# A change to a kernel

A Trainium2 kernel in raw Bass. Each change is traced through the code before it is run; then its result is given, and at the end why.

## The inputs

From the reference program:

~~~python
D_MODEL = 1024
BATCH = 1
SEQ = 256
DEPTH = 1
SB_HEADS = 8
SB_HEAD_DIM = 64
SB_WIDTH = SB_HEADS * SB_HEAD_DIM
SB_BLOCK = 128
GLA_HEADS = 4
GLA_DK = 64
GLA_DV = 128
GLA_KW = GLA_HEADS * GLA_DK
GLA_VW = GLA_HEADS * GLA_DV
GLA_RANK = 16
GLA_TAU = 16.0
GLA_CHUNK = 64
D_FF = 2816
CONV_WIDTH = 3
EPS = 1e-6
IN_SIZES = (SB_WIDTH, SB_WIDTH, SB_WIDTH,
            GLA_KW, GLA_KW, GLA_VW, GLA_VW,
            GLA_RANK,
            D_MODEL, D_MODEL)
IN_TOTAL = sum(IN_SIZES)
D_POOL = D_MODEL // 2
POOL_WINDOWS = (2, 4, 8, 16)
N_POOL_GROUPS = len(POOL_WINDOWS)
POOL_GROUP_DIM = D_POOL // N_POOL_GROUPS
V_HEAD_DIM = 64
N_HEADS = (D_MODEL // 2) // V_HEAD_DIM
D_ATTN = N_HEADS * V_HEAD_DIM
D_MIX = D_POOL + D_ATTN
QK_NOPE_DIM = 64
QK_ROPE_DIM = 32
QK_DIM = QK_NOPE_DIM + QK_ROPE_DIM
Q_LORA_RANK = D_MODEL // 4
KV_LORA_RANK = D_MODEL // 8
ROPE_THETA = 10000.0
Q_BLOCK = 128
D_IN_PROJ = D_POOL + Q_LORA_RANK + KV_LORA_RANK + QK_ROPE_DIM
N_EXPERTS = 32
def setup_inputs(seed=0):
    out = dict(first_inputs(seed))
    for name, value in second_inputs(seed + 1).items():
        if name != "x":
            out[name + "_2"] = value
    return out
def setup_inputs(seed=0):
    import zlib
    import numpy as np
    out = dict(_drawn_inputs(seed))
    spreads = {}
    factors = {'b_gate': 2.955, 'conv_b': 3.005, 'b_gate_up_2': 8.0, 'b_down_2': 8.0, 'b_router_2': 3.091}
    for name, (base, spread) in spreads.items():
        noise = np.random.default_rng([zlib.crc32(name.encode()), seed]).standard_normal(out[name].shape)
        drawn = base * np.exp(spread * noise) if base else spread * noise
        out[name] = __import__('jax').numpy.asarray(drawn.astype(out[name].dtype))
    for name, factor in factors.items():
        out[name] = (out[name] * factor).astype(out[name].dtype)
    return out
~~~

## The kernel

This version passes the check below. Parts that the changes do not touch are left out, as marked.

~~~python
from contextlib import ExitStack
import numpy as np
import concourse.bass as bass
from concourse import mybir
from concourse.alu_op_type import AluOpType as ALU
F32 = mybir.dt.float32
F32R = mybir.dt.float32r
I32 = mybir.dt.int32
U32 = mybir.dt.uint32
ACT = mybir.ActivationFunctionType
X = mybir.AxisListType.X
P = 128
T = 256
NB = T // P
D = 1024
KT = D // P
EPS = 1e-6
SB_H, SB_D = 8, 64
GLA_H, GLA_DK, GLA_DV, CH = 4, 64, 128, 64
# ... lines 20 to 27 left out
E, TOPK, FE = 32, 4, 1024
SWIGLU_ALPHA, SWIGLU_LIMIT = 1.702, 7.0
SLOTS = 64
OVER = (T * TOPK) // (SLOTS + 1)
# ... lines 32 to 70 left out
class Results:
    def __init__(self, order, s, banks, first=0):
        self.at = {name: n for n, (name, _) in enumerate(order)}
        self.order, self.s, self.banks, self.first = order, s, banks, first
# ... lines 75 to 78 left out
    def drained(self, name):
        n = self.at[name]
        who = self.order[n][1]
        return drained_sem(self.s, who), sum(w == who for _, w in self.order[: n + 1])
    def room(self, name):
        n = self.at[name]
# ... lines 85 to 92 left out
    def __call__(self, ins):
        ins.then_inc(self.sem, 1)
        self.n += 1
        self.settle()
# ... lines 97 to 102 stand in the diff
    first = []
    for c, user in ((OFF_Q, "sbq1"), (OFF_K, "sbk1"), (OFF_V, "sbv1"), (OFF_GQK, "gk"), (OFF_GV, "gv1"),
                    (OFF_GR, "gr1"), *((OFF_GATE + 512 * n, f"gate{2 * n + 1}") for n in range(4))):
        first += [(cols(w["w_in"], c, 512, 4 * h), (4, 512), user) for h in range(2)]
    for n in range(2):
        first += [(cols(m, 512 * n, 512), (4, 512), f"y{4 * n + 3}") for m in (w["w_branch_sb"], w["w_branch_gla"])]
    for n in range(2):
        first += [(cols(w["w_out"], 512 * n, 512, 4 * h), (4, 512), f"wo{n}1") for h in range(2)]
    second = []
    for c, n, user in ((512, 416, "lat1"), (0, 512, "u1")):
        second += [(cols(w["w_in_2"], c, n, 4 * h), (4, n), user) for h in range(2)]
    second.append((cols(w["w_q_b_2"], 0, 768, 0, 2), (2, 768), "qq11"))
    second.append((w["w_kv_b_2"].rearrange("p (o n) -> p o n", o=1), (1, 1024), "kv11"))
    second.append((w["w_pool_2"].rearrange("g c d -> c g d"), (4, 128), "pm1"))
    for h in range(2):
        second += [(cols(w["w_out_2"], 512 * n, 512, 4 * h), (4, 512), f"p{'pa'[h]}{n}1") for n in range(2)]
# ... lines 119 to 140 left out
        self.nc, self.w, self.s, self.t, self.out, self.banks = nc, w, s, t, out, banks
# ... lines 142 to 149 left out
        banks = [ctx.enter_context(nc.psum_tensor(f"bank{n}", [P, 512], F32)) for n in range(8)]
        def into(stack):
            def new(name, shape, dtype=F32):
                return stack.enter_context(nc.sbuf_tensor(name, [P, *shape], dtype))
# ... lines 154 to 197 left out
def nth(m, o, per, add):
    return o * per + add if m is None else m * per + (o * per + add)
def expert_landed(g, e, slot):
    before = g.n_moe // RING if slot < RING else 0
# ... lines 202 to 210 left out
def sync_program(g, sp):
# ... lines 212 to 283 left out
    sp.wait_ge(s.msq_ready, NORM_AT["mla"] + 1)
# ... lines 285 to 314 left out
    with sp.Fori(STAGED - 1, E - 1) as m:
        last = last_job(m)
        for pair in range(PAIRS):
            sp.wait_ge(*pair_used(g, last, pair))
# ... lines 319 to 326 stand in the diff
ACT_SQUARES = dict(mix=1, ffn=2, end1=4, moe=5, end2=6)
NORM_AT = {name: n for n, (name, _) in enumerate(NORMS)}
NORM_N = dict(NORMS)
def gpsimd_program(g, pool):
    s, t = g.s, g.t
    step = Steps(pool, s.pool_step)
    def triangle(ap, op, sign, fill, n=P):
        step(pool.affine_select(out=ap, in_=ap, compare_op=op, fill=fill, base=0, pattern=[[sign, n]],
                                channel_multiplier=-sign))
    step(pool.memset(t.ident[:], 0.0))
    triangle(t.ident[:], ALU.not_equal, 1, 1.0)
# ... lines 338 to 342 left out
    def rsqrt(name):
        k, n = NORM_AT[name], NORM_N[name]
        pool.wait_ge(s.msq_ready, k + 1)
        pool.tensor_tensor(t.rstd[:, k, 0:n], t.msq[:, k, 0:n], t.neg_half[:, 0:n], ALU.pow).then_inc(s.rstd_ready, 1)
# ... lines 347 to 365 left out
    pool.tensor_tensor(t.w_router[:], t.w_router[:], spread(vec(t, "ffn_norm", 0, KT), E), ALU.mult).then_inc(s.gains, 1)
# ... lines 367 to 371 left out
    for q in range(2):
        rows = slice(CH * q, CH * q + CH)
# ... lines 374 to 394 left out
    pool.wait_ge(s.rstd_ready, NORM_AT["end1"] + 1)
# ... lines 396 to 444 left out
    with pool.Fori(0, STAGED - 1) as m:
        last = pool.value_load(t.job_last[0:1, bass.ds(m, 1)], min_val=0, max_val=E + OVER - 1)
        for pair in range(PAIRS):
            pool.wait_ge(s.staged[pair], m * 16 + 16)
            pool.wait_ge(*pair_used(g, last, pair))
            pool.sem_inc(s.place_free, 1)
            for q in range(4):
# ... lines 452 to 460 stand in the diff
    step = Steps(act, s.act_step)
    for b in range(NB):
        act.dma_start(t.h[:, b, :], w["x"][b * P:(b + 1) * P, :]).then_inc(s.x_in[b], 16)
    def square(name, sem, value, b=0, scratch=None):
        k = NORM_AT[name]
        act.wait_ge(sem, value)
        scratch = t.x_n[:, 0, :] if scratch is None else scratch
        act.activation(scratch, t.h[:, b, :], ACT.Square, accum_out=t.msq[:, k, b:b + 1]).then_inc(s.act_msq, 1)
# ... lines 469 to 472 left out
    square("mix", s.x_in[0], 16)
# ... lines 474 to 478 left out
    def take(r, name, dst, src, scale=1.0, fn=ACT.Copy):
        act.wait_ge(*r.filled(name))
        act.activation(dst, src, fn, scale=scale).then_inc(r.drained(name)[0], 1)
    def pair(r, name):
        return r.bank(name)[:].rearrange("p (k n) -> p k n", k=2)
    def w_hi(n):
# ... lines 485 to 488 left out
        act.activation(t.w_hi[:, n % HI, :], t.ring[:, n % RING, :], ACT.Copy).then_inc(s.w_rounded, 1)
# ... lines 490 to 492 left out
    act.dma_start(t.g_rows[:], w["row_norm_final_g"].to_broadcast([P, D])).then_inc(s.small_in, 16)
# ... lines 494 to 506 left out
    act.activation(t.w_ga_hl[:, 0], t.w_ga[:], ACT.Copy).then_inc(s.w_ga_rounded, 1)
# ... lines 508 to 511 left out
        step(act.activation(dst, dst, ACT.Exp, scale=-1.0))
        act.activation(dst, dst, ACT.Ln, bias=1.0).then_inc(done, 1)
    for half in range(2):
# ... lines 515 to 549 left out
    act.activation(t.dec_q[:], t.cum[:], ACT.Exp, scale=-1.0 / 16).then_inc(s.gla_exp, 1)
    act.activation(t.dec_k[:], t.cum[:], ACT.Exp, scale=1.0 / 16).then_inc(s.gla_exp, 1)
    act.activation(t.dec_e[:], t.dec_e[:], ACT.Exp, scale=1.0 / 16).then_inc(s.gla_exp, 1)
# ... lines 553 to 561 left out
    for n in range(2):
        act.wait_ge(*r1.filled(f"att{n}"))
        for q in range(2):
            rows = slice(CH * q, CH * q + CH)
# ... lines 566 to 575 left out
    def o_high(n):
        pair_of = slice(2 * n, 2 * n + 2)
        act.wait_ge(*r1.drained(f"o{n}"))
        act.activation(t.o_hi[:, pair_of, :], t.o_sb[:, pair_of, :], ACT.Copy).then_inc(s.o_rounded, 1)
    def gla_high(n):
        pair_of = slice(2 * n, 2 * n + 2)
        act.wait_ge(*r1.drained(f"ogt{n}"))
        act.activation(t.gla_hi[:, pair_of, :], t.o_glaT[:, pair_of, :], ACT.Copy).then_inc(s.o_rounded, 1)
    def y_turned_high(f):
        act.wait_ge(s.y_ready, f + 1)
        act.activation(t.y_hi_T[:, f, :], t.y_T[:, f, :], ACT.Copy).then_inc(s.y_rounded, 1)
# ... lines 587 to 613 left out
    def ffn_hi(kind, turns, i0):
        n = ffn_chunk(g, kind, i0)
        act.wait_ge(s.landed[n % RING], turns * 16 + 16 * (n // RING + 1))
        act.activation(t.ff_hi[:, n % RING, :], t.ring[:, n % RING, :], ACT.Copy).then_inc(s.ff_hi_done, 1)
    def ffn_step(i, q, turns, i0):
# ... lines 619 to 626 left out
        act.activation(t.u_hi[:, q], t.ff_u[:, q], ACT.Copy).then_inc(s.u_hi_done, 1)
    def h_high(h):
        for b in range(NB):
            act.wait_ge(*r1.drained(f"hT{b}{h}"))
            act.activation(h_part(t.h_hi, b, h), h_part(t.h_nT, b, h), ACT.Copy).then_inc(s.h_rounded, 1)
# ... lines 632 to 635 left out
    square("ffn", *r1.drained("wo10"), scratch=t.ff_u[:].rearrange("p q k n -> p (q k n)"))
# ... lines 637 to 644 left out
    for b in range(NB):
        square("end1", s.rows_added, 2 * b + 2, b, t.y_att[:].rearrange("p b n -> p (b n)"))
        if b == 0:
            act.wait_ge(s.act_msq, ACT_SQUARES["end1"] - 1)
    act.wait_ge(s.rstd_ready, NORM_AT["attn"] + 1)
    for b in range(NB):
        take(r2, f"lat{b}", t.lat[:, b, :], r2.bank(f"lat{b}")[:, 0:416],
             scale=t.rstd[:, NORM_AT["attn"], b:b + 1])
    act.wait_ge(*r2.filled("nT11"))
    act.wait_ge(s.h_gained, NB)
    for b in range(NB):
        act.activation(t.h[:, b, :], t.x_n[:, b, :], ACT.Copy,
                       scale=t.rstd[:, NORM_AT["end1"], b:b + 1]).then_inc(s.h_scaled, 1)
    act.dma_start(t.g_rows[:], w["row_g_final_2"].to_broadcast([P, D])).then_inc(s.end_in, 16)
# ... lines 659 to 661 left out
    for b in range(NB):
        for n in range(2):
# ... lines 664 to 667 left out
            act.activation(t.v_tok[:, b, hs, :], src[:, :, NOPE:], ACT.Copy).then_inc(r2.drained("kv00")[0], 1)
# ... lines 669 to 671 left out
    for n in range(2):
        act.wait_ge(*r2.filled(f"pm{n}"))
        for i in range(2):
            f = 2 * n + i
            act.activation(t.y_pool[:, f, :], pair(r2, f"pm{n}")[:, i, :], ACT.Identity, bias=t.pool_b2[:, f:f + 1],
                           scale=t.pool_g2[:, f:f + 1]).then_inc(s.pool_y, 1)
    for n in range(2):
        for i in range(2):
            f = 2 * n + i
            ins = act.activation(t.y_sq[:, f, :], pair(r2, f"pm{n}")[:, i, :], ACT.Square, bias=t.pool_b1[:, f:f + 1],
                                 scale=vec(t, "pool_scale", f))
# ... lines 683 to 685 left out
    def soft(h):
        for b in range(NB):
            cs = slice(0, P) if b == 0 else slice(P, 3 * P)
            act.wait_ge(s.row_max, h // 4 + 1)
            act.activation(t.score[:, h, cs], t.score[:, h, cs], ACT.Exp, bias=t.row_m[:, h, b:b + 1],
                           accum_out=t.row_l[:, h, b:b + 1]).then_inc(s.prob_ready, 1)
# ... lines 692 to 695 left out
    for c in range(2):
        slot, value = slot_use(g.n_second + 9 + c)
        act.wait_ge(s.landed[slot], value)
        act.activation(t.pa_hi[:, c, :], t.ring[:, slot, :], ACT.Copy).then_inc(s.pa_rounded, 1)
# ... lines 700 to 702 left out
    act.activation(t.bias_hl[:], t.bias_raw[:], ACT.Copy).then_inc(s.bias_hi, 1)
    for b in range(NB):
        take(r2, f"rT{b}0", t.h_T[:, 0:4, b * P:(b + 1) * P], r2.bank(f"rT{b}0")[:].rearrange("p (k n) -> p k n", k=4))
    square("moe", *r2.drained("pa10"))
    for b in range(NB):
        take(r2, f"rT{b}1", t.h_T[:, 4:8, b * P:(b + 1) * P], r2.bank(f"rT{b}1")[:].rearrange("p (k n) -> p k n", k=4))
    act.wait_ge(s.rstd_ready, NORM_AT["moe"] + 1)
    for b in range(NB):
        act.activation(t.h_n[:, b, :], t.h[:, b, :], ACT.Copy,
                       scale=t.rstd[:, NORM_AT["moe"], b:b + 1]).then_inc(s.h_ready, 1)
# ... lines 713 to 715 left out
    act.wait_ge(s.pos_turned, 1)
    act.activation(t.pos_T[0:E, :], g.banks[4][0:E, 0:T], ACT.Copy).then_inc(s.pos_T_ready, 1)
    def y_high(m, o):
        act.wait_ge(s.mix_ready, nth(m, o, 2, 2))
# ... lines 720 to 730 stand in the diff
            act.wait_ge(s.act_ready, nth(m, o, 1, 0))
        act.activation(t.sig[:], t.gate, ACT.Sigmoid, scale=SWIGLU_ALPHA).then_inc(s.sig_ready, 1)
    def turned_act(m, o):
        act.wait_ge(s.act_turned, nth(m, o, 1, 1))
        for q in range(2):
            act.activation(t.act_T[:, 2 * q:2 * q + 2, :],
# ... lines 737 to 749 stand in the diff
    with act.Fori(0, more) as m:
# ... lines 751 to 766 stand in the diff
def vector_program(g, dve):
    s, t, w, r1, r2 = g.s, g.t, g.w, g.r1, g.r2
    step = Steps(dve, s.dve_step)
    def mean_squares(name, parts):
        k = NORM_AT[name]
        for i, (src, scratch, n) in enumerate(parts):
            step(dve.tensor_tensor_reduce(scratch, src, src, 1.0, 0.0, ALU.mult, ALU.add, t.msq[:, k, i:i + 1]))
        finish_mean(name, [n for _, _, n in parts])
    def mean_squares_with_act(name):
        k = NORM_AT[name]
        step(dve.tensor_tensor_reduce(t.x_n[:, 1, :], t.h[:, 1, :], t.h[:, 1, :], 1.0, 0.0, ALU.mult, ALU.add,
                                      t.msq[:, k, 1:2]))
        dve.wait_ge(s.act_msq, ACT_SQUARES[name])
        finish_mean(name, [D] * NB)
    def finish_mean(name, widths):
        k, m = NORM_AT[name], len(widths)
        for n in sorted(set(widths)):
            cols = [i for i, x in enumerate(widths) if x == n]
# ... lines 785 to 789 left out
    def rstd(name, i):
        return t.rstd[:, NORM_AT[name], i:i + 1]
    def have_rstd(name):
        dve.wait_ge(s.rstd_ready, NORM_AT[name] + 1)
# ... lines 794 to 799 left out
    bank, done = out_of(r1, "vec")
    dve.tensor_copy(t.vec_T[:, 0:ROWS_A], bank[:, 0:ROWS_A]).then_inc(done, 1)
    have_rstd("mix")
    for b in range(NB):
        dve.tensor_scalar(t.x_n[:, b, :], t.h[:, b, :], rstd("mix", b), None, ALU.mult).then_inc(s.x_n_ready, 1)
    dve.wait_ge(*r1.drained("vec"))
    def turned(prefix, dst, gain, b, h):
        bank, done = out_of(r1, f"{prefix}{b}{h}")
        dve.tensor_tensor(dst[:, 4 * h:4 * h + 4, b * P:(b + 1) * P], bank[:].rearrange("p (k n) -> p k n", k=4),
                          spread(vec(t, gain, 4 * h, 4), P), ALU.mult).then_inc(done, 1)
# ... lines 810 to 813 left out
    for h in range(2):
        for b in range(NB):
            bank, _ = out_of(r1, f"xT{b}{h}")
            dve.tensor_tensor(h_part(t.x_hi, b, h), bank[:].rearrange("p (k n) -> p k n", k=4),
                              spread(vec(t, "norm_mix", 4 * h, 4), P), ALU.mult).then_inc(s.x_rounded, 1)
# ... lines 819 to 829 left out
    bank, done = out_of(r1, "vecb")
# ... lines 831 to 846 left out
        part = float(np.float32(two_pi if bits == 30 else np.floor(two_pi * 2.0 ** bits) / 2.0 ** bits))
        parts.append(part)
        two_pi -= part
    for part in parts:
        step(dve.scalar_tensor_tensor(out=sin_arg, in0=t.turns[:], scalar=-part, in1=sin_arg, op0=ALU.mult,
                                      op1=ALU.add))
# ... lines 853 to 866 left out
        bank, done = out_of(r1, f"sbv{b}")
        dve.tensor_copy(t.sb_v[:, b, :], bank[:]).then_inc(done, 1)
    def two(r, name):
        bank, done = out_of(r, name)
# ... lines 871 to 875 left out
        step(dve.scalar_tensor_tensor(out=t.sb_s[:, hs, :], in0=t.z[:, hs, :], scalar=0.0, in1=t.sb_l[:, hs, :],
                                      op0=ALU.max, op1=ALU.add))
# ... lines 878 to 892 left out
    bank, done = two(r1, "gq")
    dve.tensor_scalar(t.g_q[:], bank, GLA_DK ** -0.5, None, ALU.mult).then_inc(done, 1)
    bank, done = two(r1, "gk")
# ... lines 896 to 900 left out
        bank, done = out_of(r1, f"gv{b}")
        dve.tensor_copy(t.g_v[:, b, :], bank[:]).then_inc(done, 1)
    split_lo(12)
    bank, done = out_of(r1, "ga")
    dve.tensor_copy(t.ga_T[0:RANK, :], bank[0:RANK, 0:T]).then_inc(done, 1)
    split_lo(13)
    bank, done = two(r1, "al")
# ... lines 908 to 920 left out
        ins = dve.tensor_tensor(t.dec_e[:, k, :].rearrange("p (c n) -> p c n", n=CH), by_chunk, spread(ends, CH),
                                ALU.subtract)
# ... lines 923 to 936 left out
        bank, done = two(r1, f"o{n}")
# ... lines 938 to 941 left out
        step(dve.scalar_tensor_tensor(out=t.gr[:, f, :], in0=t.gr[:, f, :], scalar=vec(t, "gla_g", f),
                                      in1=t.gr_e[:, f, :], op0=ALU.mult, op1=ALU.mult))
    split_lo(19)
    for c in range(3):
# ... lines 946 to 949 left out
        for h in range(GLA_H):
            rows, k = slice(GLA_DK * (h % 2), GLA_DK * (h % 2) + GLA_DK), h // 2
# ... lines 952 to 985 left out
        bank, done = two(r1, f"ogt{n}")
# ... lines 987 to 999 left out
        bank, done = two(r1, f"y{f}")
# ... lines 1001 to 1014 left out
    def add_mixed(n, b):
        bank, done = out_of(r1, f"wo{n}{b}")
        cols = slice(512 * n, 512 * n + 512)
# ... lines 1018 to 1047 left out
    bank, done = out_of(r1, "rb1")
# ... lines 1049 to 1087 left out
        cols = slice(512 * n, 512 * n + 512)
# ... lines 1089 to 1095 left out
        bank, done = out_of(r2, f"nT{b}{h}")
# ... lines 1097 to 1121 left out
    bank, done = out_of(r2, "rb")
# ... lines 1123 to 1150 left out
        bank, done = two(r2, f"u{n}")
        dve.tensor_tensor(t.u_pad[:, 2 * n:2 * n + 2, 16:], bank,
                          t.token_scale[:].unsqueeze(1).to_broadcast([P, 2, T]), ALU.mult).then_inc(done, 1)
    bank, done = two(r2, "qlT")
    dve.tensor_tensor(t.ql_T[:], bank, spread(vec(t, "g_q_a", 0, 2), T), ALU.mult).then_inc(done, 1)
    bank, done = out_of(r2, "kvT")
# ... lines 1157 to 1169 left out
        bank, done = two(r2, f"qT{n}")
# ... lines 1171 to 1173 left out
        bank, done = out_of(r2, f"s{h}")
# ... lines 1175 to 1182 left out
    bank, done = out_of(r2, "pss")
# ... lines 1184 to 1189 left out
    def add_out(name, norm, n, b):
        cols = slice(512 * n, 512 * n + 512)
        bank, done = out_of(r2, f"{name}{n}{b}")
# ... lines 1193 to 1200 left out
        bank, done = out_of(r2, f"av{b}")
# ... lines 1202 to 1205 left out
        bank, done = out_of(r2, f"yt{b}")
# ... lines 1207 to 1209 left out
        bank, done = out_of(r2, f"yt{b}")
# ... lines 1211 to 1221 left out
    for n in range(2):
        for b in range(NB):
            add_out("pa", "mla", n, b)
            if n == 0:
                dve.wait_ge(s.bias_hi, 1)
                rows = slice(64 * b + 32, 64 * b + 64)
# ... lines 1228 to 1235 left out
        bank, done = out_of(r2, f"lg{b}")
# ... lines 1237 to 1251 left out
    bank, done = out_of(r2, "rk")
# ... lines 1253 to 1262 left out
    def weights(pos, gate):
        for b in range(NB):
            dve.tensor_scalar(t.mix_in[:, b, :], t.iota_s[:], pos(b), None, ALU.is_equal).then_inc(s.mix_in_ready, 1)
        dve.tensor_copy(t.gate_col[:], gate).then_inc(s.mix_in_ready, 1)
# ... lines 1267 to 1277 left out
    step(dve.scalar_tensor_tensor(out=t.over[0:E, :], in0=g.banks[5][0:E, 0:1], scalar=float(2 * SLOTS),
                                  in1=t.over[0:E, :], op0=ALU.is_gt, op1=ALU.add))
# ... lines 1280 to 1289 left out
        both = g.banks[6][:].rearrange("p (k n) -> p k n", k=KT // 2)
# ... lines 1291 to 1301 left out
    step(dve.scalar_tensor_tensor(out=t.job_sel[:], in0=t.iota_f[:], scalar=t.span[:, 1:2], in1=t.sel_tmp[:],
                                  op0=ALU.is_le, op1=ALU.mult))
# ... lines 1304 to 1317 left out
    def y_low(m, o):
        dve.wait_ge(s.y_hi_ready, nth(m, o, 1, 1))
        dve.scalar_tensor_tensor(out=t.y_lo[:], in0=g.banks[4][:], scalar=t.slot_gate[:, 0:1], in1=t.y_hi[:].bitcast(F32),
                                 op0=ALU.mult, op1=ALU.subtract).then_inc(s.y_ready_moe, 1)
    def job_weights(m, o):
        dve.wait_ge(s.weights_turned, nth(m, o, 1, 0))
        at = bass.ds(nth(m, o, 1, 0), 1)
        weights(lambda b: t.job_pos[:, b, at], t.job_gate[:, :, at].squeeze(2))
    def next_job(m, o):
        at, later = (bass.ds(nth(m, o, 1, n), 1) for n in range(2))
        dve.wait_ge(s.gathered, 1 if m is None else m + 3)
# ... lines 1329 to 1331 left out
        dve.tensor_scalar(t.bias_sel[:], t.bias_col[:], t.job_sel[:, at], None, ALU.mult).then_inc(s.bias_picked, 1)
    def add_combined(m, o, b):
        dve.wait_ge(s.added, nth(m, o, 4, 4))
        dve.wait_ge(s.combined, nth(m, o, 2, b + 3))
        for c in range(2):
            cols = slice(512 * c, 512 * c + 512)
            dve.tensor_tensor(t.h[:, b, cols], t.h[:, b, cols], g.banks[2 + c][:], ALU.add).then_inc(s.added, 1)
# ... lines 1339 to 1352 left out
    dve.sem_inc(s.added, 4)
# ... lines 1354 to 1357 left out
    dve.tensor_tensor(t.x_part[:], g.banks[6][:, 0:4 * SLOTS].rearrange("p (k n) -> p k n", k=4),
                      spread(t.gain_x[:, 4:8], SLOTS), ALU.mult).then_inc(s.x_parted, 1)
    swiglu(None, 0)
    take_x(None, 1)
    def add_base(m, q):
        b, cols = q // 2, slice(512 * (q % 2), 512 * (q % 2) + 512)
        dve.wait_ge(s.base_made, q + 1)
        dve.wait_ge(s.added, nth(m, 0, 4, 4 + 2 * (q % 3)))
        dve.tensor_tensor(t.h[:, b, cols], t.h[:, b, cols], g.banks[6][:], ALU.add).then_inc(s.base_added, 1)
    def turn(m, final=False, late=False):
# ... lines 1368 to 1371 left out
        if late:
            add_base(m, 0)
            dve.wait_ge(s.base_added, 1)
        if final:
            add_base(m, 3)
            dve.wait_ge(s.base_added, 4)
# ... lines 1378 to 1382 left out
        if not final:
            take_x(m, 2)
    more = dve.value_load(t.job_count[0:1, 0:1], min_val=E - 2, max_val=E + OVER - 2)
    with dve.Fori(0, more - 1) as m:
        turn(m)
# ... lines 1388 to 1412 stand in the diff
    def open_bank(r, name):
        room = r.room(name)
        if room is not None:
            pe.wait_ge(*room)
# ... lines 1417 to 1422 left out
    def turn_quarter(r, name, src, b, h):
        bank = open_bank(r, f"{name}{b}{h}")
        for k in range(4):
            f = 4 * h + k
            ins = pe.transpose(bank[:, k * P:(k + 1) * P], src[:, b, f * P:(f + 1) * P], t.ident[:])
        ins.then_inc(r.s.filled, 1)
    def project_T(r, names, weights, src, f0=0, ready=None):
# ... lines 1430 to 1439 left out
    def project(r, name, b, weights, src, c0, n, ready=None):
        bank = open_bank(r, name)
# ... lines 1442 to 1453 left out
    bank = open_bank(r1, "vec")
    pe.transpose(bank[:, 0:ROWS_A], t.vec_a[0:ROWS_A, :], t.ident[0:ROWS_A, 0:ROWS_A]).then_inc(s.filled, 1)
# ... lines 1456 to 1461 left out
    bank = open_bank(r1, "vecb")
# ... lines 1463 to 1465 left out
    pe.transpose(bank[:, 0:ROWS_B], t.vec_b[0:ROWS_B, :], t.ident[0:ROWS_B, 0:ROWS_B]).then_inc(s.filled, 1)
# ... lines 1467 to 1476 left out
        for half, part in order:
# ... lines 1478 to 1489 left out
    def split_rows(names, n):
        into = [open_bank(r1, name) for name in names]
        for half, part in WHOLE:
            wt, xt = split_inputs(n, half, part)
            for b in range(NB):
                for k in range(4):
                    ins = pe.matmul(into[b][:], xt[:, 4 * half + k, b * P:(b + 1) * P], wt[:, k, :],
                                    start=((half, part) == (0, 0) and k == 0), stop=((half, part) == (1, 2) and k == 3),
                                    skip_group_check=True)
# ... lines 1499 to 1511 left out
    def head_scores(h):
        bank = open_bank(r1, f"z{h}")
        rows = slice(SB_D * (h % 2), SB_D * (h % 2) + SB_D)
# ... lines 1515 to 1526 left out
    bank = open_bank(r1, "ga")
    for part in range(3):
# ... lines 1529 to 1537 left out
        bank = open_bank(r1, f"c{h}")
        sp = t.sb_s[:, h, :]
# ... lines 1540 to 1542 left out
    def sb_outputs(n):
        pe.wait_ge(s.sb_w, n + 1)
        bank = open_bank(r1, f"o{n}")
        for h in range(4 * n, 4 * n + 4):
            rows, c0 = slice(SB_D * (h % 2), SB_D * (h % 2) + SB_D), T * (h // 2 % 2)
# ... lines 1548 to 1558 left out
    bank = open_bank(r1, "kend")
# ... lines 1560 to 1569 left out
        bank = open_bank(r1, f"att{n}")
# ... lines 1571 to 1579 left out
        bank = open_bank(r1, f"ds{n}")
# ... lines 1581 to 1591 left out
    for b in range(NB):
        bank = open_bank(r1, f"og{b}")
        for k in range(2):
            for h in (2 * k, 2 * k + 1):
                ins = pe.matmul(bank[:, GLA_DV * h:GLA_DV * (h + 1)], t.att[:, 4 * (h % 2) + 2 * k + b, :],
                                t.g_v[:, b, GLA_DV * h:GLA_DV * (h + 1)], start=(h == 0), stop=False,
                                skip_group_check=True)
            for c in (2 * b, 2 * b + 1):
                if c > 0:
                    ins = pe.matmul(bank[chunk_rows(c), 2 * GLA_DV * k:2 * GLA_DV * (k + 1)],
                                    t.dec_q[:, k, CH * c:CH * c + CH],
                                    t.state[:, k, c - 1].rearrange("p h n -> p (h n)"), start=False, stop=(c % 2 == 1),
                                    skip_group_check=True)
        ins.then_inc(s.filled, 1)
    def branch(f, q):
# ... lines 1607 to 1609 left out
        bank = open_bank(r1, f"y{f}") if q == 0 else r1.bank(f"y{f}")
        cols = slice(P * (f % 4), P * (f % 4) + P)
        for part, (wt, xt) in enumerate(((w_hi, x_hi), (w_lo, x_hi), (w_hi, x_lo))):
# ... lines 1613 to 1627 left out
        bank = open_bank(r1, f"ogt{n}")
# ... lines 1629 to 1637 left out
    def mixed_out(col, blocks, n):
        into = [open_bank(r1, f"wo{col}{b}") for b in blocks]
        for half, part in ((0, 0), (0, 1), (1, 0), (1, 1), (0, 2), (1, 2)):
# ... lines 1641 to 1649 left out
            for bank, b in zip(into, blocks):
                for k in range(4):
                    ins = pe.matmul(bank[:], yt[:, 4 * half + k, b * P:(b + 1) * P], wt[:, k, :],
                                    start=((half, part) == (0, 0) and k == 0), stop=((half, part) == (1, 2) and k == 3),
                                    skip_group_check=True)
# ... lines 1655 to 1687 left out
        for part, (wt, ht) in enumerate(((w_hi, t.h_hi), (w_lo, t.h_hi), (w_hi, t.h_lo))):
# ... lines 1689 to 1699 left out
    def ffn_out(i, i0, q, b, c):
        w_hi, w_lo = ffn_parts("o", i, i0)
        end = i0 == FF_STEPS - 1
        for k in range(2):
            for part, (ut, wt) in enumerate(((t.u_hi, w_hi), (t.u_hi, w_lo), (t.u_lo, w_hi))):
                last = end and k == 1 and part == 2
                ins = pe.matmul(banks[2 * b + c][:], ut[:, q, k, b * P:(b + 1) * P],
                                wt[:, k, 512 * c:512 * c + 512], start=False, stop=last,
                                skip_group_check=not last)
# ... lines 1709 to 1715 left out
    bank = open_bank(r1, "rb1")
    for b in range(NB):
        ins = pe.matmul(bank[:, b * P:(b + 1) * P], t.ones[:], t.h_diag[:, b, :], start=True, stop=True)
# ... lines 1719 to 1743 left out
    bank = open_bank(r2, "lat0")
# ... lines 1745 to 1748 left out
        ins = pe.matmul(bank[:, 0:416], t.h_nT2[:, k, 0:P], wl[k][:, 0:416], start=(k == 0), stop=(k == KT - 1))
# ... lines 1750 to 1765 left out
    bank = open_bank(r2, "rb")
    for b in range(NB):
        ins = pe.matmul(bank[:, b * P:(b + 1) * P], t.ones[:], t.diag[:, b, :], start=True, stop=True)
# ... lines 1769 to 1772 left out
    bank = open_bank(r2, "qlT")
# ... lines 1774 to 1777 left out
    bank = open_bank(r2, "kvT")
    for b in range(NB):
        ins = pe.transpose(bank[:, b * P:(b + 1) * P], t.lat_n[:, b, QL:QL + KVL], t.ident[:])
# ... lines 1781 to 1793 left out
    def bias(m, o):
# ... lines 1795 to 1799 left out
        for c in range(2):
            for n in range(2):
                rows, cols = slice(SLOTS * n, SLOTS * n + SLOTS), slice(512 * c, 512 * c + 512)
                sel = t.bias_sel[rows, SLOTS * (1 - c):SLOTS * (1 - c) + 2 * SLOTS]
                ins = pe.matmul(banks[n][:], sel, t.bias_hl[rows, cols], start=(c == 0), stop=False,
                                skip_group_check=True)
# ... lines 1806 to 1826 left out
        bank = open_bank(r2, f"pm{m}")
# ... lines 1828 to 1834 left out
        bank = open_bank(r2, f"s{h}")
# ... lines 1836 to 1838 left out
    bank = open_bank(r2, "pss")
# ... lines 1840 to 1844 left out
    def project_out(name, src, c, b):
        at = n + 7 + 2 * "pa".index(name[1]) + c
# ... lines 1847 to 1855 left out
        bank = open_bank(r2, f"pt{h}")
# ... lines 1857 to 1861 left out
        bank = open_bank(r2, f"av{b}")
# ... lines 1863 to 1870 left out
        bank = open_bank(r2, f"yt{b}")
# ... lines 1872 to 1874 left out
    def attended_out(c, b):
        bank, slot = open_bank(r2, f"pa{c}{b}"), slot_use(n + 9 + c)[0]
# ... lines 1877 to 1879 left out
        y_hi, y_lo = ([m[:, k, b * P:(b + 1) * P] for k in range(4)] for m in (t.ya_hi, t.ya_lo))
# ... lines 1881 to 1896 left out
        bank = open_bank(r2, f"lg{b}") if h == 0 else r2.bank(f"lg{b}")
# ... lines 1898 to 1913 left out
    bank = open_bank(r2, "rk")
# ... lines 1915 to 1918 left out
        ins = pe.matmul(banks[5][0:E, 0:1], t.mask[:, b, :], t.ones[:, 0:1], start=(b == 0), stop=(b == 1))
# ... lines 1920 to 1923 left out
        ins = pe.transpose(banks[4][0:E, b * P:(b + 1) * P], t.pos_e[:, b, :], t.ident[:])
# ... lines 1925 to 1942 left out
    def gate_up(m, o, e, pair):
        if pair == 0:
            pe.wait_ge(s.x_ready, nth(m, o, 2, 2))
        if m is None:
            pe.wait_ge(*expert_landed(g, e, 2 * pair))
            pe.sem_inc(s.in_place[pair], 16)
        else:
            pe.wait_ge(s.in_place[pair], e * 16 + 16)
        for n in range(2):
            for i in range(2):
                c = 2 * pair + i
                for half in range(2):
                    rows, c0 = slice(SLOTS * half, SLOTS * half + SLOTS), FE * n + 512 * half
                    ins = pe.matmul(banks[n][rows, :], t.x_T[:, c, :], job_slot(g, c)[:, c0:c0 + 512], start=False,
                                    stop=(c == GU - 1), skip_group_check=True)
# ... lines 1958 to 1961 left out
    def turn_act(m, o):
        pe.wait_ge(s.act_ready, nth(m, o, 1, 1))
        if m is not None or o > 0:
            pe.wait_ge(s.act_T_ready, nth(m, o, 2, 0))
# ... lines 1966 to 1979 stand in the diff
        pe.wait_ge(s.y_ready_moe, nth(m, o, 1, 1))
        pe.wait_ge(s.added, nth(m, o, 4, 2 * b + 4))
        for part in (t.y_hi, t.y_lo):
            for c in range(2):
                rows = slice(SLOTS * c, SLOTS * c + SLOTS)
                ins = pe.matmul(banks[2 + c][:], t.spread[rows, b * P:(b + 1) * P], part[rows, :],
                                start=(part is t.y_hi), stop=(part is t.y_lo), skip_group_check=True)
        ins.then_inc(s.combined, 1)
    def down_bias(m, o, q):
        pe.wait_ge(s.b_down_in, 16)
        if q > 0:
            pe.wait_ge(s.base_added, q)
        if q == 0 or q == 3:
            pe.wait_ge(s.x_parted, nth(m, o, 1, 1))
# ... lines 1994 to 2009 stand in the diff
        for c in range(DN):
            if c < 2:
                pe.wait_ge(s.act_T_ready, nth(m, o, 2, c + 1))
            if c % 2 == 0:
                pe.wait_ge(*expert_landed(g, e, GU + c))
            for i in range(2):
                k = 2 * (c % 2) + i
                for half in range(2):
                    rows, c0 = slice(SLOTS * half, SLOTS * half + SLOTS), D * i + 512 * half
                    ins = pe.matmul(banks[4][rows, :], t.act_T[:, k, SLOTS * (c // 2):SLOTS * (c // 2) + SLOTS],
                                    job_slot(g, GU + c)[:, c0:c0 + 512], start=(c == 0 and i == 0),
                                    stop=(c == DN - 1 and i == 1), skip_group_check=True)
            ins.then_inc(s.d_used, 1)
    pe.sem_inc(s.combined, 2)
# ... lines 2024 to 2028 left out
        ins = pe.matmul(banks[5][:, n:n + 1], sums[0:E, :], t.over[0:E, :], start=True, stop=True)
    ins.then_inc(s.starts_made, 1)
    gate_up(None, 0, 0, 0)
    bank = open_bank(r2, "gT")
    pe.wait_ge(s.sel_ready, 1)
    pe.matmul(banks[3][0:1, 0:JOBS], t.part32[0:E, :], t.job_sel[0:E, :], start=True, stop=True)
    pe.matmul(banks[3][0:1, 64:64 + E], t.span[0:E, 1:2], t.ident[0:E, 0:E], start=True,
              stop=True).then_inc(s.order_made, 1)
    pe.wait_ge(s.gates_ready, 1)
    for b in range(NB):
        ins = pe.transpose(bank[0:E, b * P:(b + 1) * P], t.gate_e[:, b, :], t.ident[:])
# ... lines 2040 to 2042 left out
    pe.wait_ge(*r2.drained("gT"))
    for b in range(NB):
        toks, pos, gate = (slice(c0, c0 + n) for c0, n in ((b * P, P), (b * JOBS, JOBS), (128 + b * JOBS, JOBS)))
        pe.matmul(banks[4][:, pos], t.pos_T[0:E, toks], t.job_sel[0:E, :], start=True, stop=False)
# ... lines 2047 to 2053 stand in the diff
    gate_up(None, 0, 0, 3)
    gather(None, 1)
    turn_act(None, 0)
    bias(None, 1)
    pe.wait_ge(s.jobs_ready, 1)
    down(None, 0, 0)
    def job_turn(m, final=False, late=False):
# ... lines 2061 to 2064 left out
        if final:
            down_bias(m, 1, 3)
        gate_up(m, 1, e, 1)
        combine(m, 0, 0)
        if late:
            down_bias(m, 1, 1)
        gate_up(m, 1, e, 2)
# ... lines 2072 to 2079 stand in the diff
            gather(m, 2)
        turn_act(m, 1)
        if not final:
            bias(m, 2)
        down(m, 1, e)
    more = pe.value_load(t.job_count[0:1, 0:1], min_val=E - 2, max_val=E + OVER - 2)
    with pe.Fori(0, more - 1) as m:
        job_turn(m)
    job_turn(more - 1, late=True)
    job_turn(more, final=True)
    last_combine(more, 1)
class Semaphores:
    def __init__(self, new):
# ... lines 2093 to 2113 left out
        self.diag_ready = new("diag_ready")
        self.k_roped = new("k_roped")
        self.end_in = new("end_in")
        self.bias_in = new("bias_in")
        self.b_down_in = new("b_down_in")
        self.angles = new("angles")
        self.rope_ready = new("rope_ready")
        self.msq_ready = new("msq_ready")
        self.rows_ready = new("rows_ready")
        self.act_msq = new("act_msq")
        self.rstd_ready = new("rstd_ready")
        self.x_n_ready = new("x_n_ready")
        self.w_rounded = new("w_rounded")
        self.w_split = new("w_split")
        self.w_used = new("w_used")
        self.w_ga_rounded = new("w_ga_rounded")
        self.w_ga_split = new("w_ga_split")
# ... lines 2131 to 2449 left out
~~~

## The check

Each version is built for the chip and then run in the instruction-level simulator with its race detector on. The run must end, and the outputs must be finite and agree with the reference within bounds. A version can fail by a data race, a semaphore race, a deadlock, NaN or inf, wrong values, a read of memory that it has not written, or a refusal by the build. The simulator fills memory that was never written with NaN and refuses most reads of bytes that still belong to an earlier tile.

## Change 1, to the kernel above

~~~diff
--- before.py
+++ after.py
@@ -97,6 +97,7 @@
 def spread(ap, n):
     shape = [int(x) for x in ap.shape]
     return ap.unsqueeze(len(shape)).to_broadcast(shape + [n])
+LAST_BANK = {(0, 0): 6, (0, 1): 5, (1, 0): 2, (1, 1): 3}
 def front_chunks(w):
     def cols(m, c0, n, k0=0, kt=4):
         return m[k0 * P:(k0 + kt) * P, c0:c0 + n].rearrange("(k p) n -> p k n", p=P)
@@ -319,8 +320,8 @@
             sp.dma_start(pair_slot(g, pair), gate_up[m + 1, pair]).then_inc(s.in_place[pair], 16)
         for h in range(2):
             next_down(m, last, h)
-    sp.wait_ge(s.out_ready, 1)
-    sp.dma_start(g.out[P:2 * P, :], t.h[:, 1, :]).then_inc(s.stored, 16)
+    sp.wait_ge(s.out_ready, 2)
+    sp.dma_start(g.out[0:P, :], t.h[:, 0, :]).then_inc(s.stored, 16)
     sp.wait_ge(s.stored, 16 * NB)
 NORMS = (("mix", NB), ("gla", NB * GLA_H), ("ffn", NB), ("end1", NB), ("attn", NB), ("lat", 2 * NB), ("pool", NB),
          ("mla", NB), ("moe", NB), ("end2", NB))
@@ -452,9 +453,6 @@
                 cols = slice(1024 * q, 1024 * q + 1024)
                 ins = pool.tensor_copy(pair_slot(g, pair)[:, cols], stage_place(g, pair)[:, cols])
             ins.then_inc(s.in_place[pair], 16)
-    pool.wait_ge(s.end_in, 16)
-    pool.wait_ge(s.rows_ready, 1)
-    pool.tensor_tensor(t.bias_raw[:], t.h[:, 0, :], t.g_rows[:], ALU.mult).then_inc(s.end_gained, 1)
     rsqrt("end2")
 def scalar_program(g, act):
     s, t, w, r1, r2 = g.s, g.t, g.w, g.r1, g.r2
@@ -720,11 +718,11 @@
         act.wait_ge(s.combined, nth(m, o, 2, 2))
         act.wait_ge(s.d_used, nth(m, o, DN, DN))
         act.activation(t.y_hi[:], g.banks[4][:], ACT.Copy, scale=t.slot_gate[:, 0:1]).then_inc(s.y_hi_ready, 1)
-    def mix(m, o):
+    def mix(m, o, bank):
         act.wait_ge(s.weights_turned, nth(m, o, 1, 1))
         act.wait_ge(s.combined, nth(m, o, 2, 2))
-        act.activation(t.spread[:], g.banks[5][:, 0:T], ACT.Copy).then_inc(s.mix_ready, 1)
-        act.activation(t.slot_gate[:], g.banks[5][:, T:T + 1], ACT.Copy).then_inc(s.mix_ready, 1)
+        act.activation(t.spread[:], bank[:, 0:T], ACT.Copy).then_inc(s.mix_ready, 1)
+        act.activation(t.slot_gate[:], bank[:, T:T + 1], ACT.Copy).then_inc(s.mix_ready, 1)
     def sigmoid(m, o):
         act.wait_ge(s.gate_ready, nth(m, o, 1, 1))
         if m is not None or o > 0:
@@ -737,13 +735,13 @@
                            g.banks[7][:, 256 * q:256 * q + 256].rearrange("p (k n) -> p k n", k=2),
                            ACT.Copy).then_inc(s.act_T_ready, 1)
     take(r2, "gT", t.gate_T[0:E, :], r2.bank("gT")[0:E, 0:T])
-    mix(None, 0)
+    mix(None, 0, g.banks[5])
     sigmoid(None, 0)
     turned_act(None, 0)
     def turn(m, final=False):
         y_high(m, 0)
         sigmoid(m, 1)
-        mix(m, 1)
+        mix(m, 1, g.banks[7 if final else 5])
         turned_act(m, 1)
     act.wait_ge(s.jobs_ready, 1)
     more = act.value_load(t.job_count[0:1, 0:1], min_val=E - 2, max_val=E + OVER - 2)
@@ -751,16 +749,19 @@
         turn(m)
     turn(more, final=True)
     y_high(more, 1)
-    square("end2", s.rows_ready, 1)
     k = NORM_AT["end2"]
-    act.wait_ge(s.rows_ready, 2)
-    act.activation(t.x_n[:, 1, 0:512], t.h[:, 1, 0:512], ACT.Square, accum_out=t.msq[:, k, 1:2]).then_inc(s.act_msq, 1)
-    act.wait_ge(s.end_gained, 1)
+    for n, (b, c) in enumerate(((0, 0), (1, 0), (1, 1))):
+        act.wait_ge(s.combined, nth(more, 1, 2, b + 3))
+        act.activation(t.x_n[:, 0, 0:512], g.banks[LAST_BANK[b, c]][:], ACT.Square,
+                       accum_out=t.msq[:, k, (0, 1, 3)[n]:(0, 1, 3)[n] + 1]).then_inc(s.act_msq, 1)
+        act.wait_ge(s.act_msq, ACT_SQUARES["end2"] + n)
     act.wait_ge(s.rstd_ready, NORM_AT["end2"] + 1)
-    act.activation(t.h[:, 0, :], t.bias_raw[:], ACT.Copy, scale=t.rstd[:, NORM_AT["end2"], 0:1]).then_inc(
-        s.out_ready_act, 1)
-    act.wait_ge(s.out_ready_act, 1)
-    act.dma_start(g.out[0:P, :], t.h[:, 0, :]).then_inc(s.stored, 16)
+    for c in (1, 0):
+        act.wait_ge(s.end_gained, 2 - c)
+        act.activation(t.h[:, 1, 512 * c:512 * c + 512], t.bias_raw[:, 512 * c:512 * c + 512], ACT.Copy,
+                       scale=t.rstd[:, k, 1:2]).then_inc(s.out_ready_act, 1)
+    act.wait_ge(s.out_ready_act, 2)
+    act.dma_start(g.out[P:2 * P, :], t.h[:, 1, :]).then_inc(s.stored, 16)
 def vec(t, name, n=0, count=1):
     c = (VEC_A[name] if name in VEC_A else ROWS_A + VEC_B[name]) + n
     return t.vec_T[:, c:c + count]
@@ -1388,25 +1389,27 @@
     turn(more - 1, late=True)
     turn(more, final=True)
     y_low(more, 1)
-    dve.wait_ge(s.base_added, 2 * NB)
-    for b in range(NB):
-        dve.wait_ge(s.combined, nth(more, 1, 2, b + 3))
-        for c in range(2):
-            cols = slice(512 * c, 512 * c + 512)
-            step(dve.tensor_tensor(t.h[:, b, cols], t.h[:, b, cols], g.banks[2 * b + c][:], ALU.add))
-            if (b, c) == (0, 1) or (b, c) == (1, 0):
-                dve.sem_inc(s.rows_ready, 1)
     k = NORM_AT["end2"]
-    half = slice(512, D)
-    step(dve.tensor_tensor_reduce(t.x_n[:, 1, half], t.h[:, 1, half], t.h[:, 1, half], 1.0, 0.0, ALU.mult, ALU.add,
+    bank = {at: g.banks[n] for at, n in LAST_BANK.items()}
+    dve.wait_ge(s.combined, nth(more, 1, 2, 3))
+    step(dve.tensor_copy(t.x_n[:, 1, 0:512], bank[0, 1][:]))
+    step(dve.tensor_tensor_reduce(t.x_n[:, 1, 512:D], t.x_n[:, 1, 0:512], t.x_n[:, 1, 0:512], 1.0, 0.0, ALU.mult, ALU.add,
                                   t.msq[:, k, 2:3]))
-    dve.wait_ge(s.act_msq, ACT_SQUARES["end2"] + 1)
-    step(dve.tensor_tensor(t.msq[:, k, 1:2], t.msq[:, k, 1:2], t.msq[:, k, 2:3], ALU.add))
+    def gained(c):
+        dve.wait_ge(s.combined, nth(more, 1, 2, 4))
+        cols = slice(512 * c, 512 * c + 512)
+        dve.tensor_tensor(t.bias_raw[:, cols], bank[1, c][:], t.g_rows[:, cols], ALU.mult).then_inc(s.end_gained, 1)
+    dve.wait_ge(s.end_in, 16)
+    gained(1)
+    dve.wait_ge(s.act_msq, ACT_SQUARES["end2"] + 2)
+    step(dve.tensor_tensor(t.msq[:, k, 0:2], t.msq[:, k, 0:2], t.msq[:, k, 2:4], ALU.add))
     finish_mean("end2", [D] * NB)
+    gained(0)
     have_rstd("end2")
-    dve.wait_ge(s.end_in, 16)
-    dve.scalar_tensor_tensor(out=t.h[:, 1, :], in0=t.h[:, 1, :], scalar=rstd("end2", 1), in1=t.g_rows[:], op0=ALU.mult,
-                             op1=ALU.mult).then_inc(s.out_ready, 1)
+    for c in range(2):
+        cols = slice(512 * c, 512 * c + 512)
+        dve.scalar_tensor_tensor(out=t.h[:, 0, cols], in0=bank[0, c][:], scalar=rstd("end2", 0), in1=t.g_rows[:, cols],
+                                 op0=ALU.mult, op1=ALU.mult).then_inc(s.out_ready, 1)
 JOB_DVE_STEPS = 1
 def tensor_program(g, pe):
     s, t, r1, r2, banks = g.s, g.t, g.r1, g.r2, g.banks
@@ -1966,14 +1969,14 @@
         for k in range(4):
             ins = pe.transpose(banks[7][:, k * P:(k + 1) * P], t.act[:, k:512:4], t.ident[:])
         ins.then_inc(s.act_turned, 1)
-    def turn_weights(m, o):
+    def turn_weights(m, o, bank):
         pe.wait_ge(s.mix_in_ready, nth(m, o, 3, 3))
         if m is not None or o > 0:
             pe.wait_ge(s.mix_ready, nth(m, o, 2, 0))
         for b in range(NB):
-            pe.transpose(banks[5][:, b * P:(b + 1) * P], t.mix_in[:, b, :], t.ident[:])
+            pe.transpose(bank[:, b * P:(b + 1) * P], t.mix_in[:, b, :], t.ident[:])
         for b in range(NB):
-            ins = pe.matmul(banks[5][:, T:T + 1], t.mix_in[:, b, :], t.gate_col[:, b:b + 1], start=(b == 0),
+            ins = pe.matmul(bank[:, T:T + 1], t.mix_in[:, b, :], t.gate_col[:, b:b + 1], start=(b == 0),
                             stop=(b == 1))
         ins.then_inc(s.weights_turned, 1)
     def combine(m, o, b):
@@ -1994,16 +1997,19 @@
         b, c = q // 2, q % 2
         pe.matmul(banks[6][:], t.gate_T[0:E, b * P:(b + 1) * P], t.b_down[0:E, 512 * c:512 * c + 512], start=True,
                   stop=True).then_inc(s.base_made, 1)
+    def rows_so_far(b, c):
+        pe.matmul(banks[LAST_BANK[b, c]][:], t.ident[:], t.h[:, b, 512 * c:512 * c + 512], start=True, stop=False,
+                  skip_group_check=True)
     def last_combine(m, o):
-        pe.wait_ge(s.added, nth(m, o, 4, 4))
-        pe.wait_ge(s.y_ready_moe, nth(m, o, 1, 1))
-        for b in range(NB):
-            for part in (t.y_hi, t.y_lo):
+        for part, ready in ((t.y_hi, s.y_hi_ready), (t.y_lo, s.y_ready_moe)):
+            pe.wait_ge(ready, nth(m, o, 1, 1))
+            for b in range(NB):
                 for c in range(2):
                     rows = slice(SLOTS * c, SLOTS * c + SLOTS)
-                    ins = pe.matmul(banks[2 * b + c][:], t.spread[rows, b * P:(b + 1) * P], part[rows, :],
-                                    start=(part is t.y_hi), stop=(part is t.y_lo), skip_group_check=True)
-            ins.then_inc(s.combined, 1)
+                    ins = pe.matmul(banks[LAST_BANK[b, c]][:], t.spread[rows, b * P:(b + 1) * P], part[rows, :],
+                                    start=False, stop=(part is t.y_lo), skip_group_check=True)
+                if part is t.y_lo:
+                    ins.then_inc(s.combined, 1)
     def down(m, o, e):
         if m is not None or o > 0:
             pe.wait_ge(s.y_ready_moe, nth(m, o, 1, 0))
@@ -2047,7 +2053,7 @@
         pe.matmul(banks[4][:, pos], t.back[0:E, :], t.block[0:E, :], start=False, stop=True)
         ins = pe.matmul(banks[4][:, gate], t.gate_T[0:E, toks], t.job_sel[0:E, :], start=True, stop=True)
     ins.then_inc(s.tables_made, 1)
-    turn_weights(None, 0)
+    turn_weights(None, 0, banks[5])
     gate_up(None, 0, 0, 2)
     pe.wait_ge(s.picked, 3 * NB)
     gather_one(KT // 2, KT // 2)
@@ -2072,8 +2078,19 @@
         combine(m, 0, 1)
         if late:
             down_bias(m, 1, 2)
+        if final:
+            pe.wait_ge(s.base_added, 2 * NB)
+            pe.wait_ge(s.added, nth(m, 0, 4, 6))
+            rows_so_far(0, 0)
         gate_up(m, 1, e, 3)
-        turn_weights(m, 1)
+        turn_weights(m, 1, banks[7 if final else 5])
+        if final:
+            pe.wait_ge(s.added, nth(m, 0, 4, 8))
+            rows_so_far(1, 0)
+            rows_so_far(1, 1)
+            pe.wait_ge(s.mix_ready, nth(m, 0, 2, 2))
+            rows_so_far(0, 1)
+            pe.wait_ge(s.mix_ready, nth(m, 1, 2, 2))
         if late:
             pe.wait_ge(s.base_added, 3)
         if not final:
~~~

### Trace

1. The hunks, in order.
- `LAST_BANK` maps (0,0), (0,1), (1,0), (1,1) to banks 6, 5, 2, 3.
- SP waits `out_ready` 2 and stores `h[:,0]`.
- Pool drops its `end_in` and `rows_ready` waits and its write of `bias_raw`.
- ACT `mix` takes a bank: 5, or 7 in the final turn.
- ACT's tail squares banks 6, 2, 3 into `msq` columns 0, 1, 3, then scales `bias_raw` into `h[:,1]` and stores it.
- DVE's tail copies bank 5 and squares it into column 2, writes `bias_raw` from banks 3 and 2, and writes `h[:,0]` from banks 6 and 5.
- PE `turn_weights` takes a bank. `rows_so_far` puts `h` into the four banks by identity matmul. `last_combine` accumulates there with `start=False`.
- PE's final turn gains waits and the four `rows_so_far` calls.

2. Do the waits on the base rows and `added` cover each `h` read and bank? Let m = more. `added` starts at 4 and gains 4 per turn: 4m+4 on entry to the final turn, 4m+6 after `add_combined` for b=0, 4m+8 after b=1. `rows_so_far(0, 0)` waits `base_added` 4 and `added` nth(m,0,4,6) = 4m+6, so `h[:,0]` is final. Bank 6 was last written by `down_bias(m, 1, 3)` and read by `add_base(m,3)`, whose increment is the fourth. The last gather's read is covered by the `x_parted` wait in that `down_bias`. Rows of b=1 wait 4m+8, after which DVE has finished with banks 2 and 3. Both points are ordered.

3. Bank 5 and `rows_so_far(0, 1)`. `mix_ready` is 2 after the prologue and 2m+2 after turn m-1. The PE waits nth(m,0,2,2) = 2m+2, so ACT's last read of bank 5 is over. The final `turn_weights` went to bank 7, so bank 5 has no later reader of old data.

4. Bank 7 holds the turned weights between two uses by `turn_act`. The earlier `turn_act` was read by ACT in `turned_act`; `down(m-1,1)` waited `act_T_ready` for both halves (c = 0 and 1), so PE has already seen those reads end. The later `turn_act(m, 1)` follows `pe.wait_ge(s.mix_ready, nth(m, 1, 2, 2))` = 2m+4, reached only after both ACT copies of the final `mix`. Neither use overlaps.

5. Can that new wait lock up? ACT must pass `sigmoid(m, 1)`, needing `gate_ready` m+2, then `mix`, needing `weights_turned` and `combined` 2m+4. Gate_up pair 3, `combine(m,0,1)` and `turn_weights` all stand in front of the wait in PE order. `added` 4m+8 needs only `combined` 2m+4. DVE's unprinted lines lie between; the printed swiglu dependencies ask nothing of PE past that point. No cycle appears.

6. Does accumulation survive from `rows_so_far` to `last_combine`? `start=True` over all 128 partitions and 512 columns sets every bit. After it come `gate_up` (banks 0, 1), `turn_weights` and `turn_act` (bank 7) and `down` (bank 4). No other matmul starts in banks 6, 5, 2 or 3; the Trainium skill's PSUM page confines a clear to its own 2 KiB bank. The sum is h plus the high and low products, as before. `ident` and `h` are SBUF operands and 512 columns fit a bank.

7. Removed waits in `last_combine`. `added` now stands earlier with the same value. The y_hi part waits `y_hi_ready` nth(m,1,1,1) = m+2: ACT makes m+1 in its turns and the last in `y_high(more, 1)`. `spread` is complete by `mix_ready` 2m+4. y_lo waits `y_ready_moe` m+2. `combined` is 2m+4 beforehand, then 2m+5 after bank 5 of b=0 and 2m+6 after b=1. Consumers wait nth(more,1,2,3) = 2m+5 and nth(more,1,2,4) = 2m+6. MATMULs complete in program order, so each increment covers the two banks of its block.

8. `msq`. Earlier ACT squares total 5, so the three make 6, 7, 8; ACT waits `ACT_SQUARES["end2"] + n`, the same figures, which also orders its reuse of `x_n[:,0,0:512]`. DVE waits 8 and adds columns 0:2 and 2:4: row 0 gets (0,0)+(0,1), row 1 gets (1,0)+(1,1). NORMS has an entry of width 8, so column 3 exists. DVE's own column 2 passed through `step`.

9. `bias_raw` and `g_rows`. Pool's removed waits were `end_in` and `rows_ready`; DVE now waits `end_in` 16 itself. The bias readers of `bias_raw` lie far back, and DVE waited `bias_hi`. `gained(1)` raises `end_gained` to 1 and `gained(0)` to 2; ACT waits 2-c, so c=1 takes 1 and c=0 takes 2. Each wait matches its half.

10. Output writes. DVE overwrites `h[:,0]` and ACT `h[:,1]`; PE's reads of both precede `combined` 2m+5, which each engine has awaited. The final DVE instructions have one PSUM input each, legal for VectorE. `out_ready` reaches 2, `out_ready_act` 2, and `stored` 32 from the two stores.

11. Do ACT and DVE meet in one bank at the tail? At `combined` 2m+5 ACT reads bank 6 and DVE bank 5. DVE's `gained(1)` then reads bank 3 with only `combined` 2m+6 and `end_in` before it. ACT's third square also reads bank 3, and `end_gained` is awaited only afterwards. Nothing orders these two reads, and by rough cost (DVE copy plus reduce against two ACT squares) they may well overlap. The Trainium skill's PSUM page says that reads by two engines of one bank and quadrant at once raise a collision on silicon. Here the check is the simulator's detector. Neither access writes, so no order changes a value; whether the detector counts two reads as a conflict is not shown. `gained(0)` on bank 2 and the last reads of 6 and 5 follow `act_msq` 8, so only bank 3 is exposed.

12. Names: every printed `mix` and `turn_weights` call passes a bank, and `LAST_BANK` is module level.

13. Weighing: counts, banks and sums agree throughout. The riskiest new PSUM write, bank 7 between turned weights and `turn_act`, is closed by `pe.wait_ge(s.mix_ready, nth(m, 1, 2, 2))`. The one open point is the unordered pair of reads of bank 3, harmless to values but a possible bank conflict. A pass is the likelier forecast, with B as the alternative.

Verdict before the run: it passes the check (chance of passing: 62 in 100).

### Result

The version failed with a data race.

~~~text
PsumBankConflict: PSUM bank conflict (core 0): DVE READ(bank3) and the earlier Activation READ(bank3) both use PSUM bank 3, partitions 0-31, and nothing orders them: the earlier instruction is Activation instruction #443 and engine DVE is only synchronized with Activation instructions through #440.
Prior Instruction I-1346 : ACT Activation wait:S[combined]>=R[Activation_tmp_1340] out=[dt.float32@x_n_set:[[2048, 128], [1, 512]], dt.float32@msq_set+75:[[80, 128], [1, 1]]] in=[dt.float32@bank3_set:[[512, 128], [1, 512]], 0, 1, 0] func=ActivationFunctionType.Square  update:S[act_msq]++1
Current Instruction I-2701 : DVE TensorTensor wait:S[combined]>=R[DVE_tmp_2698] out=[dt.float32@bias_raw_set+512:[[1024, 128], [1, 512]]] in=[dt.float32@bank3_set:[[512, 128], [1, 512]], dt.float32@g_rows_set+512:[[1024, 128], [1, 512]]] op=AluOpType.mult  update:S[end_gained]++1
~~~

## Trying a fix

Step 11 found this: Prior I-1346, Activation #443, is the third square, and Current I-2701 is `gained(1)`, both reading bank 3. DVE's synchronization stops at #440. `gained(1)` must follow the existing `act_msq` 8 wait; placed after `finish_mean`, it leaves the mean first and needs no new semaphore.

~~~diff
--- before.py
+++ after.py
@@ -1401,8 +1401,8 @@
         dve.tensor_tensor(t.bias_raw[:, cols], bank[1, c][:], t.g_rows[:, cols], ALU.mult).then_inc(s.end_gained, 1)
     dve.wait_ge(s.end_in, 16)
-    gained(1)
     dve.wait_ge(s.act_msq, ACT_SQUARES["end2"] + 2)
     step(dve.tensor_tensor(t.msq[:, k, 0:2], t.msq[:, k, 0:2], t.msq[:, k, 2:4], ALU.add))
     finish_mean("end2", [D] * NB)
+    gained(1)
     gained(0)
     have_rstd("end2")
~~~

`act_msq` 8 counts all three tail squares, so both `gained` reads follow ACT's last PSUM read. `end_gained` still rises for half 1, then half 0, and ACT awaits it only after the squares, so no cycle forms. The remaining risk is a fault hidden behind this one: an output hazard in the tail or wrong values, since the failed run never compared its outputs. The traced counts and sums make a pass likely. Chance of passing: 87 in 100.

The patched version passed the check.

The pass confirms the cause: with `gained(1)` behind the `act_msq` 8 wait, the conflict is gone and the outputs agree with the reference; the patched version was not run on a chip. It cures the fault and keeps the change. It gives up the overlap of that multiply with ACT's squares. The place directly after the wait would also do, as would an ACT wait for `end_gained` 1 before its third square, so "must follow" in the try was too strong.

## Why change 1 failed

The rule that decides: two engines may not be unordered on one PSUM bank and quadrant, reads included. The message applies it, and the Trainium skill's PSUM page states it for silicon. Before the change the tail had no such pair: ACT's end squares read `t.h` in SBUF, and DVE alone read banks 0 to 3 there.

A chip is at risk too: the page reports a `PSUM_COLLISION` error and mostly wrong data for colliding readers when they overlap in time (not run).

The trace in hindsight. Step 11 found the exact pair, then let it go with "Neither access writes, so no order changes a value; whether the detector counts two reads as a conflict is not shown." It is true that neither access writes, but the PSUM page contradicts the conclusion that values are safe: reads against reads are included, and colliding readers mostly get wrong data. The check's failure list names a data race, and the result files this PSUM bank conflict as one. Step 13 therefore called the pair "harmless to values" and forecast a pass on a fault already in hand.

The printed code was enough: `dve.wait_ge(s.combined, nth(more, 1, 2, 4))` is the same event ACT awaits, and the DVE tail's first wait on `act_msq` stood after `gained(1)`. Step 11's remark that only bank 3 is exposed holds, and the patched version passed with that one call moved. The counts in steps 7 and 8 hold as well.

To carry over. When a change lets two engines access one PSUM bank and quadrant, check that every such pair of accesses is ordered, read against read included; a shared wait on the producer orders neither reader against the other.
